# A change to a kernel

A Trainium2 kernel in raw Bass. Each change is traced through the code before it is run; then its result is given, and at the end why.

## The inputs

From the reference program:

~~~python
D_MODEL = 1024
BATCH = 1
SEQ = 256
DEPTH = 2
HEAD_DIM = 64
BRANCH_WIDTH = D_MODEL
N_BRANCH = 3
SSM_INNER = BRANCH_WIDTH
SSM_HEAD_DIM = 64
SSM_HEADS = SSM_INNER // SSM_HEAD_DIM
SSM_GROUPS = 4
SSM_HEADS_PER_GROUP = SSM_HEADS // SSM_GROUPS
SSM_STATE = 128
SSM_CONV_DIM = SSM_INNER + 2 * SSM_GROUPS * SSM_STATE
CONV_WIDTH = 4
SSD_CHUNK = 128
SWA_HEADS = BRANCH_WIDTH // HEAD_DIM
SWA_KV_HEADS = 4
SWA_GROUP = SWA_HEADS // SWA_KV_HEADS
SWA_WINDOW = 128
SWA_BLOCK = 128
FOX_HEADS = BRANCH_WIDTH // HEAD_DIM
FOX_BLOCK = 128
ROPE_THETA = 10000.0
NORM_EPS = 1e-6
IN_SIZES = (SSM_CONV_DIM, SSM_INNER, SSM_HEADS,
            SWA_HEADS * HEAD_DIM, SWA_KV_HEADS * HEAD_DIM, SWA_KV_HEADS * HEAD_DIM, BRANCH_WIDTH,
            FOX_HEADS * HEAD_DIM, FOX_HEADS * HEAD_DIM, FOX_HEADS * HEAD_DIM, FOX_HEADS, BRANCH_WIDTH,
            N_BRANCH * D_MODEL)
N_IN = sum(IN_SIZES)
DEPTH_2 = 1
MEM_LEN = 256
SSM_WIDTH = 512
SSM_GROUP = 16
SSM_STATE_2 = 64
def setup_inputs(seed=0):
    out = dict(first_inputs(seed))
    for name, value in second_inputs(seed + 1).items():
        if name != "x":
            out[name + "_2"] = value
    return out
def setup_inputs(seed=0):
    import zlib
    import numpy as np
    out = dict(_drawn_inputs(seed))
    spreads = {}
    factors = {'sinks': 3.731,
     'g_mem_2': 8.0,
     'lam_re_2': 64.0,
     'log_dt_2': 173.504,
     'c_im_2': 28.816,
     'g_q_2': 26.126,
     'g_k_2': 35.378,
     'g_qm_2': 6.594,
     'g_km_2': 7.961,
     'b_group_2': 52.976,
     'b_expert_2': 36.951,
     'lam_im_2': 8.0,
     'b_re_2': 8.0,
     'b_im_2': 8.0,
     'c_re_2': 8.0,
     'w_glu_2': 4.385,
     'g_ffn_2': 6.909}
    for name, (base, spread) in spreads.items():
        noise = np.random.default_rng([zlib.crc32(name.encode()), seed]).standard_normal(out[name].shape)
        drawn = base * np.exp(spread * noise) if base else spread * noise
        out[name] = __import__('jax').numpy.asarray(drawn.astype(out[name].dtype))
    for name, factor in factors.items():
        out[name] = (out[name] * factor).astype(out[name].dtype)
    return out
~~~

## The kernel

This version passes the check below. Parts that the changes do not touch are left out, as marked.

~~~python
from contextlib import ExitStack
from dataclasses import dataclass
import itertools
import numpy as np
import concourse.bass as bass
from concourse import mybir
F32 = mybir.dt.float32
F32R = mybir.dt.float32r
BF16 = mybir.dt.bfloat16
I32 = mybir.dt.int32
ALU = mybir.AluOpType
ACT = mybir.ActivationFunctionType
AX = mybir.AxisListType.X
ADD, SUB, MUL, MAX, MIN = ALU.add, ALU.subtract, ALU.mult, ALU.max, ALU.min
P = 128
D = 1024
S = 256
T = S // P
# ... lines 19 to 27 left out
CH = 512
# ... lines 29 to 40 left out
SG, SH, SN = 32, 16, 64
ST = SG * SN // P
# ... lines 43 to 50 stand in the diff
SLOT_QUARTERS = SLOTS // 256
LAST_START = [SLOTS - (P // 2 if paired else P) for paired in PAIRED]
UNITS_OF = 12
N_UNITS = UNITS_OF * BLOCKS
RING, LOOK = 8, 6
# ... lines 56 to 82 left out
def braid(main, **sides):
    for side, pieces in BRAID:
        next(sides[side])
        for _ in range(pieces):
# ... lines 87 to 100 left out
class Own:
# ... lines 102 to 104 left out
    def did(self, inst, sem=None, value=None):
        sem = self.sem if sem is None else sem
        if value is None:
            value = self.n.get(sem.name, 0) + 1
        self.n[sem.name] = value
        inst.then_inc(sem, 1)
        self.last = (sem, value)
# ... lines 112 to 152 left out
def build(nc, d, out):
    ctx = ExitStack()
    with ctx:
# ... lines 156 to 159 left out
        def over_tile(name, cols, tile, skip=0, dt=F32R):
            return nc.alloc_sbuf_tensor_at(name, [P, cols], dt, offset=starts[tile] + 4 * skip)
# ... lines 162 to 164 left out
        in_ident, in_consts, in_cols, in_rows, in_mem, in_pos = (sem("in_" + n) for n in ("ident", "consts", "cols", "rows", "mem", "pos"))
# ... lines 166 to 173 left out
        full = [sem(f"full{i}") for i in range(8)]
# ... lines 175 to 188 left out
        in_moe = [sem(f"in_moe{i}") for i in range(6)]
# ... lines 190 to 195 left out
        consts = sb("consts", 1280)
# ... lines 197 to 201 left out
        R = [sb(f"r{i}", T * D) for i in range(11)]
        w_raw = sb("w_raw", 6 * PK * CH)
        w_halves = [(sb(f"w_hi{i}", PK * CH, F32R), sb(f"w_lo{i}", PK * CH, F32R)) for i in range(4)]
        bias_rows = [sb(f"bias{i}", CH) for i in range(2)]
# ... lines 206 to 208 left out
        scratch = [sb(f"scratch{i}", CH) for i in range(4)]
# ... lines 210 to 213 left out
        selmask = sb("selected_mask", T * S, BF16)
        bank_all = ctx.enter_context(nc.psum_tensor("bank", [P, 8 * CH], F32))
        banks = [bank_all[:, i * CH:(i + 1) * CH] for i in range(8)]
        ident, upto, ones_gt = consts[:, 0:128], consts[:, 128:256], consts[:, 256:512]
        ones, above = consts[:, 256:384], consts[:, 384:512]
# ... lines 219 to 274 left out
        def split(tag, src, pair, n_k, ready=None, heads=None, col0=None, whole=False):
            scaled_splits[0] += col0 is not None and not whole
            return Split(tag, src, pair, n_k, ready, heads, col0, scaled_splits[0], whole)
        def cols_of(tag, w, c0, n, dst3, dcol, kind="plain", scale=None, lhs=hT, whole=False):
            got = []
            for o in range(0, n, CH):
                m = min(CH, n - o)
                got.append(Chunk((tag, o // CH), lhs, w[:, c0 + o:c0 + o + m], KD, m, kind,
                                 dst=lambda t, o=o, m=m: dst3[:, t, dcol + o:dcol + o + m], scale=scale, whole=whole))
            return got
        def mix_of(tag, y3, n_k, wg, wp, bias, first, lhs=None, **ready):
            whole = n_k < KD
            yk = lhs if lhs is not None else (y_all[:, 0:n_k, :],) if whole else tuple(a[:, 0:n_k, :] for a in yT)
            hk = (h_all,) if whole else hT
            sp = None if y3 is None else split(tag, y3, yk, n_k, whole=whole, **ready)
            got = []
            for i, n0 in enumerate(range(0, D, CH)):
                got.append(Chunk((tag, "gate", i), hk, wg[:, n0:n0 + CH], KD, CH, "gate", bias=None if bias is None else bias[:, n0:n0 + CH],
                                 split=sp if i == 0 else None, whole=whole))
                got.append(Chunk((tag, "branch", i), yk, wp[:, n0:n0 + CH], n_k, CH, "branch", first=first, needs=sp,
                                 dst=lambda t, n0=n0: m3[:, t, n0:n0 + CH], whole=whole))
            return got
        def out_of(tag, w, ready, whole=False, scale=None):
# ... lines 298 to 329 left out
        for l in range(LAYERS):
# ... lines 331 to 334 left out
            thin = Chunk(("narrow", l), hT, d["w_narrow"][l], KD, NARROW, "turned", dst=scratch[0][0:NARROW, 0:S], pk=KD)
# ... lines 336 to 348 left out
            L.append(e)
# ... lines 350 to 368 left out
        def gate_place(tag):
            if tag == "dsa":
                return lambda n, t: scratch[2 * n + t][:, :]
            tile = R[{"mem": 7, "ssm": 5}[tag]]
            return lambda n, t: tile[:, (2 * n + t) * CH:(2 * n + t + 1) * CH]
        def mix2(i, tag, y3, wup, lhs=None, first=False, **ready):
            yk, place = (y_all[:, 0:4, :],) if lhs is None else lhs, gate_place(tag)
            sp = None if y3 is None else split((tag, 2), y3, yk, 4, whole=True, **ready)
# ... lines 377 to 389 left out
        pieces = []
        def add_pieces(c):
            if c.pk == KD:
                pieces.append((c.src.rearrange("p (k n) -> p k n", k=KD), c.n, KD))
                return
            for k0 in range(0, c.n_k, PK):
                pieces.append((c.src[k0 * P:(k0 + PK) * P, :].rearrange("(k p) n -> p k n", p=P), c.n, PK))
# ... lines 397 to 402 left out
        n_halved = len(pieces)
# ... lines 404 to 406 left out
        def first_unit(x):
            return 0 if x == 0 else UNITS_OF * x - 4
        def units_in(x):
            return 8 if x == 0 else UNITS_OF if x < BLOCKS else 4
        def step_of(u):
            return (0, u) if u < 8 else (1 + (u - 8) // UNITS_OF, (u - 8) % UNITS_OF)
        def whole_unit(u):
            x, i = step_of(u)
            return PAIRED[x - 1] and x > 0 and i in ((8, 9) if x < BLOCKS else (0, 1))
        halved_units = [u for u in range(N_UNITS) if not whole_unit(u)]
        halved_before = list(itertools.accumulate((not whole_unit(u) for u in range(N_UNITS)), initial=0))
# ... lines 418 to 421 left out
            return hi[:, c:c + D], lo[:, c:c + D]
        def halves_due(u):
# ... lines 424 to 433 stand in the diff
        windows = [tuple(by_k(over_tile(f"window_{n}{i}", KD * P, *window_at[n, i])[:, :], KD) for n in ("hi", "lo")) for i in range(2)]
        def stationary(x):
# ... lines 436 to 448 left out
        slots = over_tile("slots", T * SLOTS, "scratch0")[:, :].rearrange("p (t s) -> p t s", t=T)
        router = by_k(R[1][:, 0:KD * (NGRP + EXP)], KD)
# ... lines 451 to 458 stand in the diff
        position = bias_rows[1][:, 240:244]
        start_f, before, beyond = (bias_rows[1][:, 248 + 36 * i:248 + 36 * i + BLOCKS] for i in range(3))
        key_col, rank_col, count_col, offset_col = (bias_rows[1][0:EXP, 460 + i:461 + i] for i in range(4))
        expert_i = bias_rows[1][:, 464:464 + BLOCKS].bitcast(I32)
        offset_all, count_all = (scratch[2][:, 224 + 36 * i:224 + 36 * i + BLOCKS] for i in range(2))
        order_cols = scratch[2][0:EXP, 0:EXP + 3 * BLOCKS]
        ahead, ahead_count = scratch[2][0:EXP, 160:192], scratch[2][0:EXP, 192:224]
        position_i = bias_rows[1][:, 376:380].bitcast(I32)
        start_i = bias_rows[1][:, 384:384 + BLOCKS].bitcast(I32)
        row_i = bias_rows[1][:, 424:424 + BLOCKS].bitcast(I32)
        unit_row, lane, index_row = consts[:, 1088:1216], consts[:, 1267:1268], consts[:, 1218:1250]
        counting, stacked = consts[:, CH:2 * CH], consts[:, CH:CH + P // 2]
# ... lines 471 to 473 left out
        def halves(n):
            hi, lo = w_halves[n % 4]
            _, cols, k = pieces[n]
            return tuple(a[:, 0:k * cols].rearrange("p (k n) -> p k n", k=k) for a in (hi, lo))
        def raw_of(n):
            c = (n % 6) * PK * CH
            _, cols, k = pieces[n]
            return w_raw[:, c:c + k * cols].rearrange("p (k n) -> p k n", k=k)
        acc, used_at, last_pv = {}, {}, {}
# ... lines 483 to 492 left out
        def tensor_program(e):
# ... lines 494 to 507 left out
            def transposes(key, blocks, width=4, first=0):
                for g, b0 in enumerate(range(0, len(blocks), width), first):
# ... lines 510 to 512 left out
                    done.then_inc(full[b], 1)
            def blocks_of(y3, n_k):
                return [y3[:, t, k * P:(k + 1) * P] for t in range(T) for k in range(n_k)]
            def do_split(s):
                if s.ready is not None and not s.by_columns:
                    e.wait_ge(*s.ready)
                w = width_of(s)
                for g, _, k in groups_of(s):
                    t = g % T if s.by_columns else g * w // s.n_k
                    if s.heads is not None:
# ... lines 523 to 528 left out
            def await_split(s, group=None):
                if group is not None:
                    await_drained(("split", s.tag, group))
                elif s.col0 is None or s.whole:
# ... lines 533 to 550 left out
            def used(n, inst):
                inst.then_inc(w_used, 1)
                n_used[0] += 1
                used_at[n] = (w_used, n_used[0])
            def dense(chunks):
                for c in chunks:
                    if c.split is not None:
                        do_split(c.split)
                    by_columns = c.needs is not None and c.needs.by_columns
                    if c.needs is not None:
                        await_split(c.needs, 1 if by_columns else None)
                    if c.out == "turned":
# ... lines 563 to 566 left out
                        done.then_inc(full[b], 1)
                        used_at[n] = (full[b], acc[(c.name, 0)][1])
                        yield
                        continue
                    if c.whole:
                        mine = []
                        for i in range(T * c.n_k // PK):
# ... lines 574 to 576 left out
                            if t == 0:
                                mine.append(whole_piece())
# ... lines 579 to 584 left out
                            if k0 + PK == c.n_k:
                                done.then_inc(full[b], 1)
                                used_at[n] = (full[b], acc[(c.name, t)][1])
                            elif t == T - 1:
# ... lines 589 to 593 left out
                    if c.bias is not None:
                        slot = n_bias[0] % 2
                        n_bias[0] += 1
                        e.wait_ge(in_bias[slot], 16 * ((n_bias[0] + 1) // 2))
                        for t, (b, bank) in enumerate(got):
                            done = e.matmul(bank[:, 0:c.n], inverse[:, t * P:(t + 1) * P], bias_halves[slot][:, 0:c.n], start=True, stop=False)
                        done.then_inc(bias_used, 1)
                    for k0 in range(0, c.n_k, c.pk):
                        if c.halved is not None and k0 in (0, 4):
# ... lines 603 to 607 left out
                        for t, (b, bank) in enumerate(got):
                            for k in range(PK):
                                kk = k0 + k
                                done = product(bank[:, 0:c.n], tuple(a[:, kk, t * P:(t + 1) * P] for a in c.lhs), (hi[:, k, :], lo[:, k, :]),
                                               kk == 0 and c.bias is None, kk == c.n_k - 1)
                            if ends:
                                done.then_inc(full[b], 1)
# ... lines 615 to 619 left out
            def attention(tag, units, heads, dv, keys_of, products, rest, v_of, p_buf, pT_buf):
                per_bank = min(CH // dv, heads)
                filled = {}
                for i in range(len(units) + 2):
                    if i < len(units):
# ... lines 625 to 630 left out
                        for j in range(2):
                            last[j].then_inc(full[got[j][0]], 1)
                    if 1 <= i <= len(units):
# ... lines 634 to 641 left out
                        done.then_inc(full[b], 1)
                    if i >= 2:
# ... lines 644 to 647 left out
                        for j in range(2):
# ... lines 649 to 660 left out
                            if filled[g] == per_bank:
                                done.then_inc(full[b], 1)
                    yield
            def mamba(l):
                for half in range(2):
                    await_drained((((f"xbc{half}", l), 1), 1))
                    transposes(("raw", l, half), blocks_of(xbc[half], KD))
                    if half == 0:
# ... lines 669 to 672 left out
                        done.then_inc(full[b], 1)
# ... lines 674 to 683 left out
                e.matmul(bank[:, 16:32], upto, adt[:, 1, :], start=True, stop=True).then_inc(full[b], 1)
# ... lines 685 to 687 left out
                for g in range(0, GROUPS, 2):
# ... lines 689 to 691 left out
                    done.then_inc(full[b], 1)
                yield
                for t in range(T):
# ... lines 695 to 697 left out
                    done.then_inc(full[b], 1)
                yield
                todo = [(t, g) for t in range(T) for g in range(GROUPS)]
                for n in range(len(todo) + 1):
                    if n < len(todo):
# ... lines 703 to 707 left out
                        done.then_inc(full[b], 1)
                    if n >= 1:
# ... lines 710 to 719 left out
                        done.then_inc(full[b], 1)
# ... lines 721 to 743 left out
            def forget(l):
# ... lines 745 to 752 left out
                done.then_inc(full[b], 1)
# ... lines 754 to 800 left out
            def sparse():
# ... lines 802 to 806 left out
                for t in range(T):
                    for par in range(2):
# ... lines 809 to 812 left out
                        done.then_inc(full[b], 1)
# ... lines 814 to 818 left out
                def masks(h, t, dst):
                    return e.matmul(dst, idbf[:, :], selmask[:, t * S:(t + 1) * S], start=False, stop=True)
# ... lines 821 to 833 left out
            def ssm():
# ... lines 835 to 837 left out
                def inputs(u):
                    k, j2 = divmod(u, 2)
                    e.wait_ge(in_b[k % 2], 32 * (k // 2 + 1))
                    for w in range(2):
# ... lines 842 to 844 left out
                        done.then_inc(full[b], 1)
                def outputs(k):
# ... lines 847 to 853 left out
                    done.then_inc(full[b], 1)
# ... lines 855 to 867 left out
                for k in range(0, 4, 2):
# ... lines 869 to 872 left out
                    done.then_inc(full[b], 1)
# ... lines 874 to 878 left out
            def route_quarter(q):
# ... lines 880 to 886 left out
                if q == 3:
                    done.then_inc(full[b], 1)
# ... lines 889 to 899 left out
            def moe():
                gate_up, down, turned, chosen_banks, misc = Banks([0, 1]), Banks([2, 3]), Banks([4]), Banks([5, 6]), Banks([7])
                route_quarter(2)
                turn_quarter(3)
                route_quarter(3)
# ... lines 905 to 917 stand in the diff
                def select(q, f, ring=chosen_banks):
                    i, half = divmod(f, 2)
# ... lines 920 to 924 left out
                    done.then_inc(full[b], 1)
                def turn_hidden(x):
# ... lines 927 to 939 left out
                    done.then_inc(full[b], 1)
# ... lines 941 to 947 left out
                for x in range(BLOCKS + 1):
                    for i in range(units_in(x)):
                        u = first_unit(x) + i
# ... lines 951 to 960 left out
                        if i == units_in(x) - 4 and x:
                            await_drained(("hid", x - 1))
# ... lines 963 to 969 stand in the diff
                        else:
# ... lines 971 to 981 left out
                            else:
                                k = i % 4
                                for n, (b, bank) in enumerate(got):
# ... lines 985 to 990 left out
                                    done = product(bank[:, :], tuple(a[:, k * P:(k + 1) * P] for a in hid_t[(x - 1) % 2]),
# ... lines 992 to 998 stand in the diff
            for l in range(LAYERS):
# ... lines 1000 to 1019 left out
        def vector_program(v):
# ... lines 1021 to 1023 left out
            def await_full(key):
                b, n = acc[key]
                v.wait_ge(full[b], n)
# ... lines 1027 to 1032 left out
            def ts(out_, a, s1, s2, op0, op1=None, sem=None, value=None):
                o.did(v.tensor_scalar(out_, a, s1, s2, op0) if op1 is None else v.tensor_scalar(out_, a, s1, s2, op0, op1), sem, value)
            def stt(out_, a, s1, b, op0, op1, sem=None, value=None):
                o.did(v.scalar_tensor_tensor(out_, a, s1, b, op0, op1), sem, value)
            def rsqrt(r, x, scale, tmp, by=None):
                var, guess = (var_made, rs_guess) if by is None else by
                ts(x, x, scale, EPS, MUL, ADD, var)
                v.wait_ge(guess, nx(guess))
                for _ in range(1 if by is None else 2):
# ... lines 1042 to 1060 left out
            def split_half(s, half):
                for j in range(T):
# ... lines 1063 to 1066 left out
                    tt(by_k(scratch[2 + j][:, :], 4), by_k(bank[:, :], 4), bc(small_cols[:, s.col0 + 4 * half:s.col0 + 4 * half + 4], P), MUL, drained[b], n)
                for j in range(T):
                    hi, lo = (a[:, 4 * half:4 * half + 4, j * P:(j + 1) * P] for a in s.pair)
                    v.wait_ge(half_made, nx(half_made))
                    tt(lo, by_k(scratch[2 + j][:, :], 4), hi.bitcast(F32), SUB, split_made)
# ... lines 1072 to 1083 left out
            def do_split(s):
                groups = list(groups_of(s))
                w = width_of(s)
                if s.whole:
                    for g, (dst,), k in groups if s.col0 is not None else ():
# ... lines 1089 to 1091 left out
                if s.col0 is None:
# ... lines 1093 to 1097 left out
                for g in range(len(groups) + 1):
                    if g < len(groups):
# ... lines 1100 to 1103 left out
                        tt(by_k(scratch[2 + g % 2][:, 0:w * P], w), by_k(bank[:, 0:w * P], w), bc(small_cols[:, s.col0 + k:s.col0 + k + w], P), MUL, drained[b], n)
                    if g:
                        hi, lo = groups[g - 1][1]
                        v.wait_ge(half_made, nx(half_made))
                        tt(lo, by_k(scratch[2 + (g - 1) % 2][:, 0:w * P], w), hi.bitcast(F32), SUB, split_made)
            def evict(c, tiles):
                for t in tiles if c.out != "turned" else ():
                    if c.out == "silu":
                        e_t = scratch[n_silu[0] % 2]
# ... lines 1113 to 1116 left out
                    elif c.out == "branch" and c.whole:
# ... lines 1118 to 1126 left out
                    elif c.out == "branch":
                        await_drained(((c.name[0], "gate", c.name[2]), t))
                        b, n, bank = await_full((c.name, t))
                        if c.first:
                            stt(c.dst(t), scratch[2 + t][:, :], 1.0, bank[:, :], ADD, MUL, drained[b], n)
                        else:
                            stt(scratch[2 + t][:, :], scratch[2 + t][:, :], 1.0, bank[:, :], ADD, MUL, drained[b], n)
                            o.prev()
                            tt(c.dst(t), c.dst(t), scratch[2 + t][:, :], ADD, merged_ready)
                    elif c.out == "residual":
# ... lines 1137 to 1142 left out
            def feed(upto):
                while n_fed[0] <= min(upto, n_halved - 1):
# ... lines 1145 to 1180 left out
            def mamba(l):
# ... lines 1182 to 1184 left out
                offset = small_cols[:, col["conv_b"]:col["conv_b"] + 16]
# ... lines 1186 to 1466 left out
            def sparse():
# ... lines 1468 to 1504 left out
                for t in range(T):
# ... lines 1506 to 1536 left out
                    ts(selmask[:, t * S:(t + 1) * S], isc, -1.0, -NEG, ADD, MUL, sel_ready)
# ... lines 1538 to 1634 left out
            def first_of_highest(x, m, top, hot, key):
                order = consts[:, 1056:1056 + m].unsqueeze(1).to_broadcast([P, T, m])
# ... lines 1637 to 1646 left out
            def low_half(n):
                v.wait_ge(m_hi, n + 1)
                hi, lo = unit_halves(n)
                tt(lo, unit_raw(halved_units[n]), hi.bitcast(F32), SUB, m_lo)
# ... lines 1651 to 1655 left out
            def bridge():
                yield
# ... lines 1658 to 1663 stand in the diff
                gain_quarter(1)
                yield
                gain_quarter(2)
                yield
            def route():
# ... lines 1669 to 1696 left out
                over_groups(second, h2)
                tt(hot1, hot1, hot2, ADD)
                o.prev()
                over_groups(chosen, h1)
# ... lines 1701 to 1707 stand in the diff
                stt(key, total, 64.0, key, MUL, ADD)
                stt(key_col, total_col, 64.0, lane[0:EXP, :], MUL, ADD)
# ... lines 1710 to 1718 left out
                for i, col in enumerate((lane[0:EXP, :], count_col)):
                    ts(order_cols[:, EXP + i * BLOCKS:EXP + (i + 1) * BLOCKS], block_rank[0:EXP, :], rank_col, col, ALU.is_equal, MUL, order_in)
# ... lines 1721 to 1727 stand in the diff
                o.prev()
                tt(tok(place), tok(bank[:, 0:T * EXP]), offset.unsqueeze(1).to_broadcast([P, T, EXP]), ADD, drained[b], n)
                tt(count_all, by_rank[:, EXP + BLOCKS:EXP + 2 * BLOCKS], block_skip, SUB)
                tt(offset_all, by_rank[:, EXP + 2 * BLOCKS:EXP + 3 * BLOCKS], block_skip, ADD, drained[bo], no)
                o.prev()
                tt(placed, both, place.unsqueeze(1).to_broadcast([P, 2, T * EXP]), MUL)
# ... lines 1734 to 1746 left out
            def starts():
                tt(start_f, offset_all, block_last, MIN)
                o.prev()
                o.did(v.tensor_copy(start_i, start_f), starts_ready)
                tt(before, offset_all, start_f, SUB)
                o.prev()
                tt(beyond, before, count_all, ADD)
# ... lines 1754 to 1761 left out
            def low_quarter(q):
                half, t = QUARTERS[q]
                dst, src = quarter_of(q)
                v.wait_ge(ht_hi_made, q + 1)
                stt(dst[1], src, row_r[:, t:t + 1], dst[0].bitcast(F32), MUL, SUB, ht_lo_made)
# ... lines 1767 to 1785 left out
            def move_window(x):
# ... lines 1787 to 1790 left out
                start = v.value_load(start_i[0:1, x:x + 1], min_val=0, max_val=LAST_START[x])
                if x >= 2:
                    v.wait_ge(m_used, first_unit(x - 2) + 8)
                v.tensor_copy(window_parts(x)[1], xs[1][:, :, bass.DynSlice(start, SLOTS - LAST_START[x])]).then_inc(window_lo, 1)
            def moe():
# ... lines 1796 to 1822 stand in the diff
                            v.wait_ge(drained[bg], ng)
                            bu, nu = acc[("up", y)]
                            v.wait_ge(m_used, first_unit(y) + 8)
# ... lines 1826 to 1829 left out
                        if x and i == (3 if x < BLOCKS else 0):
# ... lines 1831 to 1833 left out
                            if PAIRED[x - 1]:
                                whole, part = hid_whole[(x - 1) % 2], hid_part[(x - 1) % 2]
                                o.did(v.tensor_tensor(whole, gate_t[(x - 1) % 2], bank[:, FF // 2:FF], MUL), drained[b], n)
# ... lines 1837 to 1842 stand in the diff
                            tt(part[1], whole[:, P:2 * P], part[0].bitcast(F32), SUB, hid_halves)
# ... lines 1844 to 1850 stand in the diff
                            move_window(x + 1)
                        if (x, i) == (1, 5):
# ... lines 1853 to 1863 left out
            def first(l):
# ... lines 1865 to 1871 left out
                if l == 0:
                    v.wait_ge(in_ident, 16)
                    v.wait_ge(in_consts, 16)
                    o.did(v.tensor_copy(maskbf[:, 0:3 * P], consts[:, 512:896]))
                    o.did(v.tensor_copy(picks[:, :], consts[:, 1250:1267]))
# ... lines 1877 to 1910 left out
        def scalar_program(a):
# ... lines 1912 to 1915 left out
            def await_full(key):
                b, n = acc[key]
                a.wait_ge(full[b], n)
# ... lines 1919 to 1922 left out
            def feed(upto):
                while n_fed[0] <= min(upto, n_halved - 1):
# ... lines 1925 to 1927 left out
                    if n >= 4:
                        a.wait_ge(*used_at[n - 4])
# ... lines 1930 to 1945 left out
            def split_half(s, half):
                for j in range(T):
                    await_drained(("split", s.tag, 2 * half + j))
                    a.copy(s.pair[0][:, 4 * half:4 * half + 4, j * P:(j + 1) * P], by_k(scratch[2 + j][:, :], 4)).then_inc(half_made, 1)
            def do_split(s):
                w = width_of(s)
                if s.whole:
                    for g, (dst,), k in groups_of(s) if s.col0 is None else ():
                        b, bank = await_full(("split", s.tag, g))
                        if s.scale is None:
# ... lines 1956 to 1959 left out
                for g, (hi, lo), k in groups_of(s):
                    if s.col0 is None:
                        b, bank = await_full(("split", s.tag, g))
                        a.copy(hi, by_k(bank[:, 0:w * P], w)).then_inc(half_made, 1)
                    else:
                        await_drained(("split", s.tag, g))
                        a.copy(hi, by_k(scratch[2 + g % 2][:, 0:w * P], w)).then_inc(half_made, 1)
            def evict(c, tiles):
# ... lines 1968 to 1973 left out
                for t in tiles:
                    if c.out == "plain":
# ... lines 1976 to 1978 left out
                        else:
                            by = row_r if c.scale is None else row_q
                            a.mul(c.dst(t), bank[:, 0:c.n], by[:, t:t + 1]).then_inc(drained[b], 1)
                    elif c.out == "silu":
# ... lines 1983 to 1985 left out
                        a.activation(scratch[len(silus) % 2][:, 0:c.n], bank[:, 0:c.n], ACT.Tanh, scale=row_h[:, t:t + 1]).then_inc(tanh_made, 1)
                        silus.append((c.name, t))
                    elif c.out == "gate" and c.whole:
                        b, bank = await_full((c.name, t))
                        a.activation(c.dst(t), bank[:, :], ACT.Tanh, scale=0.5).then_inc(drained[b], 1)
                    elif c.out == "gate":
                        if gate_free[t] is not None:
                            a.wait_ge(*gate_free[t])
                        if t == 0 and c.split is not None and c.split.col0 is not None and not c.split.whole:
                            a.wait_ge(split_made, 4 * c.split.order)
                        b, bank = await_full((c.name, t))
                        a.activation(scratch[2 + t][:, :], bank[:, :], ACT.Tanh, scale=row_h[:, t:t + 1]).then_inc(drained[b], 1)
# ... lines 1998 to 2183 left out
            def move_window(x):
# ... lines 2185 to 2188 left out
                start = a.value_load(start_i[0:1, x:x + 1], min_val=0, max_val=LAST_START[x])
                if x >= 2:
                    a.wait_ge(m_used, first_unit(x - 2) + 8)
# ... lines 2192 to 2198 stand in the diff
                    await_full(("router",))
                a.copy(unit_halves(n)[0], unit_raw(u)).then_inc(m_hi, 1)
# ... lines 2201 to 2223 left out
            def moe():
                square_quarter(3).then_inc(squares_summed, 1)
                a.wait_ge(token_factor, 1)
# ... lines 2227 to 2234 stand in the diff
                    for i in range(units_in(x)):
                        u = first_unit(x) + i
# ... lines 2237 to 2250 left out
                        for n in halves_due(u):
                            high_half(n)
                        if x and PAIRED[x - 1] and i == (4 if x < BLOCKS else 0):
                            await_drained(("hid", x - 1))
                            a.copy(hid_part[(x - 1) % 2][0], hid_whole[(x - 1) % 2][:, P:2 * P]).then_inc(hid_product, 1)
# ... lines 2256 to 2262 stand in the diff
                            move_window(x + 1)
                        if x < BLOCKS and i == 5:
                            b, n = acc[("gate", x)]
                            a.wait_ge(m_used, first_unit(x) + 4)
# ... lines 2267 to 2325 left out
        def pool_program(g):
# ... lines 2327 to 2340 left out
            def gate_biases(upto):
                every = [c for l in range(LAYERS) for c in L[l]["forget"] + L[l]["last"] if c.bias is not None]
                for c in every[n_bias[0]:upto]:
# ... lines 2344 to 2348 left out
            def scale_quarter(k):
                c0, c1 = quarter_mats(k)[2:4]
                tmc = [r[:, :].rearrange("p (i c) -> p i c", i=4) for r in bias_rows]
# ... lines 2352 to 2364 left out
            def braided():
                g.wait_ge(bias_used, sum(c.bias is not None for e in L for c in e["forget"] + e["last"]))
# ... lines 2367 to 2393 left out
            for l in range(LAYERS):
                per = len([c for c in L[l]["forget"] + L[l]["last"] if c.bias is not None])
# ... lines 2396 to 2405 left out
        def sync_program(s):
            n_piece, n_fed = [0], [0]
            def feed(upto):
                while n_fed[0] <= min(upto, len(pieces) - 1):
                    n = n_fed[0]
                    n_fed[0] += 1
                    if n >= 6 + n_halved:
                        s.wait_ge(*used_at[n - 6])
                    elif n >= 6:
                        s.wait_ge(w_lo, n - 5)
                    s.dma_start(raw_of(n), pieces[n][0]).then_inc(in_raw[n % 6], 16)
# ... lines 2417 to 2445 left out
            def ssm():
                yield
                for u in range(8):
                    if u in (1, 3):
                        for w in range(2):
                            b, n = acc[("bu", u // 2, 1, w)]
                            s.wait_ge(full[b], n)
                        load_b(u // 2 + 2)
                    if u in (3, 5):
                        b, n = acc[("ys", (u - 3) // 2)]
                        s.wait_ge(full[b], n)
# ... lines 2457 to 2467 left out
            s.dma_start(ident, d["consts"][:, 0:P]).then_inc(in_ident, 16)
# ... lines 2469 to 2472 left out
            s.dma_start(consts[:, P:1280], d["consts"][:, P:1280]).then_inc(in_consts, 16)
# ... lines 2474 to 2487 left out
            s.wait_ge(full[b], n)
# ... lines 2489 to 2491 left out
                load_b(k)
                load_c(k)
# ... lines 2494 to 2511 stand in the diff
                wr = R[1][:, 0:KD * n_r].rearrange("p (k n) -> p k n", k=KD)
# ... lines 2513 to 2516 left out
                s.dma_start(counting, d["consts"][:, 1280:1280 + CH]).then_inc(in_counting, 16)
                s.dma_start(bias_rows[0][:, 0:3 * BLOCKS], d["consts"][:, 1280 + CH:1280 + CH + 3 * BLOCKS]).then_inc(in_blocks, 16)
                b, n = acc[("split", ("mem", 2), 1)]
                s.wait_ge(full[b], n)
# ... lines 2521 to 2533 stand in the diff
            s.wait_ge(stored, 16 * T)
def shape_constants():
# ... lines 2536 to 2559 left out
    c[:, 1280 + CH:] = BLOCK_RANK + BLOCK_SKIP + LAST_START
    return c
def kernel(**inputs):
# ... lines 2563 to 2568 left out
    def add(v):
        c0 = sum(x.shape[1] for x in cols)
        cols.append(v.reshape(-1, P).T)
        return c0
    for l in range(LAYERS):
# ... lines 2574 to 2576 left out
        at.append(e)
    e = {n: add(a[n + "_2"][0]) for n in ("g_mem", "g_mix", "g_ffn", "lam_re", "lam_im", "d_skip")}
    e["log_dt"] = add(np.repeat(a["log_dt_2"][0], SN))
    at.append(e)
    rows, rat = [], []
    def addr(v):
        r0 = sum(len(x) for x in rows)
        rows.append(v.reshape(-1))
        return r0
    for l in range(LAYERS):
        rat.append(addr(a["dt_bias"][l]))
# ... lines 2588 to 2592 left out
    rat.append(e)
# ... lines 2594 to 2603 left out
    arrays = {"x": a["x"][0], "w_in": a["w_in"], "w_proj": a["w_proj"], "w_out": a["w_out"],
              "consts": shape_constants(), "cols": np.concatenate(cols, 1), "rows": np.concatenate(rows)[None, :],
# ... lines 2606 to 2612 left out
    for n in ("w_mem_kv", "w_glu", "w_up_ssm", "w_up_dsa", "w_up_mem", "w_group", "w_expert", "w_gate", "w_up", "w_down"):
        arrays[n] = a[n + "_2"][0]
    feed, d = {}, {}
    for n, v in arrays.items():
        v = np.ascontiguousarray(v)
        feed["in_" + n] = v
        d[n] = nc.dram_tensor("in_" + n, v.shape, mybir.dt.from_np(v.dtype), kind="ExternalInput").ap()
    d["cols_at"], d["rows_at"] = at, rat
    d["gate_rows"] = nc.dram_tensor("gate_rows", (3, LAYERS * 3 * D), F32R, kind="Internal").ap()
    d["y_rows"] = nc.dram_tensor("y_rows", (2 * S, D), F32, kind="Internal").ap()
    out = nc.dram_tensor("out_x", (S, D), F32, kind="ExternalOutput").ap()
# ... lines 2624 to 2626 left out
~~~

## The check

Each version is built for the chip and then run in the instruction-level simulator with its race detector on. The run must end, and the outputs must be finite and agree with the reference within bounds. A version can fail by a data race, a semaphore race, a deadlock, NaN or inf, wrong values, a read of memory that it has not written, or a refusal by the build. The simulator fills memory that was never written with NaN and refuses most reads of bytes that still belong to an earlier tile.

## Change 1, to the kernel above

~~~diff
--- before.py
+++ after.py
@@ -43,8 +43,8 @@
 TOPK = min(256, S // 4)
 EXP, FF = 32, 512
 NGRP, EPG = 4, 8
-BLOCK_RANK = [0, 0, 1, 1, 2, 2] + list(range(3, EXP))
-BLOCK_SKIP = [0, P, 0, P, 0, P] + [0] * (EXP - 3)
+BLOCK_RANK = [0, 0, 1, 1, 2, 3, 4, 5, 6, 2] + list(range(7, EXP))
+BLOCK_SKIP = [0, P, 0, P, 0, 0, 0, 0, 0, P] + [0] * (EXP - 7)
 BLOCKS = len(BLOCK_RANK)
 PAIRED = [min(S, 2 * S // (r + 1)) - skip <= P // 2 for r, skip in zip(BLOCK_RANK, BLOCK_SKIP)]
 SLOTS = 2 * S
@@ -424,10 +424,13 @@
             return range(*(min(halved_before[u + i] + LOOK, len(halved_units)) for i in range(2)))
         def slot_of(i):
             return R[8 + i][:, :] if i < 3 else w_raw[:, (i - 3) * 2 * D:(i - 2) * 2 * D]
+        def load_of(u):
+            x, i = step_of(u)
+            return (i // 2, x) if x < BLOCKS and i < 8 else (4 + i % 4 // 2, x - 1)
         def unit_raw(u):
-            return slot_of((u // 2) % 6)[:, (u % 2) * D:(u % 2 + 1) * D]
+            return slot_of(load_of(u)[0])[:, (u % 2) * D:(u % 2 + 1) * D]
         def fill_steps(x):
-            return (3, 4, 5, 6, 7) if x == 0 else (1, 3, 5) if x == 1 else ()
+            return (6, 7) if x == 0 else (0, 1, 2, 3, 4, 5) if x == 1 else ()
         ht = [tok(over_tile(f"ht_{n}", T * D, f"r{2 + i}")[:, :]) for i, n in enumerate(("hi", "lo"))]
         xs = tuple(by_k(over_tile(f"xs_{n}", KD * SLOTS, f"r{4 + 2 * j}")[:, :], KD) for j, n in enumerate(("hi", "lo")))
         window_at = {("hi", 0): ("r2", 0), ("lo", 0): ("r2", D), ("hi", 1): ("scratch2", 0), ("lo", 1): ("r0", D)}
@@ -451,8 +454,10 @@
         gain_row = R[1][:, D:2 * D]
         block_rank, block_skip, block_last = (bias_rows[0][:, i * BLOCKS:(i + 1) * BLOCKS] for i in range(3))
         count, offset = bias_rows[0][:, 108:140], bias_rows[0][:, 140:172]
-        chosen, second = (bias_rows[0][:, 240 + 64 * i:304 + 64 * i] for i in range(2))
-        both = bias_rows[0][:, 240:368].rearrange("p (c e) -> p c e", c=2)
+        chosen_bf = nc.alloc_sbuf_tensor_at("chosen", [P, 2 * T * EXP], BF16, offset=starts["bias0"] + 4 * 240)
+        chosen, second = (chosen_bf[:, i * T * EXP:(i + 1) * T * EXP] for i in range(2))
+        upto_bf, ones_bf = selmask[:, 0:P], selmask[:, P:2 * P]
+        both = chosen_bf[:, :].rearrange("p (c e) -> p c e", c=2)
         place = bias_rows[0][:, 368:432]
         key = bias_rows[0][:, 432:464]
         placed = bias_rows[1][:, 112:240].rearrange("p (c e) -> p c e", c=2)
@@ -905,13 +910,13 @@
                 e.wait_ge(mask_ready, 1)
                 b, bank = take(misc, ("count",))
                 m0, m1 = chosen[:, 0:EXP], chosen[:, EXP:2 * EXP]
-                e.matmul(bank[:, 0:EXP], upto, m0, start=True, stop=True)
-                e.matmul(bank[:, EXP:2 * EXP], ones, m0, start=True, stop=False)
-                e.matmul(bank[:, EXP:2 * EXP], upto, m1, start=False, stop=True)
-                e.matmul(bank[:, 2 * EXP:3 * EXP], ones, m0, start=True, stop=False)
-                e.matmul(bank[:, 2 * EXP:3 * EXP], ones, m1, start=False, stop=True)
-                e.matmul(bank[0:EXP, 3 * EXP:3 * EXP + 1], m0, ones[:, 0:1], start=True, stop=False)
-                e.matmul(bank[0:EXP, 3 * EXP:3 * EXP + 1], m1, ones[:, 0:1], start=False, stop=True).then_inc(full[b], 1)
+                e.matmul(bank[:, 0:EXP], upto_bf, m0, start=True, stop=True)
+                e.matmul(bank[:, EXP:2 * EXP], ones_bf, m0, start=True, stop=False)
+                e.matmul(bank[:, EXP:2 * EXP], upto_bf, m1, start=False, stop=True)
+                e.matmul(bank[:, 2 * EXP:3 * EXP], ones_bf, m0, start=True, stop=False)
+                e.matmul(bank[:, 2 * EXP:3 * EXP], ones_bf, m1, start=False, stop=True)
+                e.matmul(bank[0:EXP, 3 * EXP:3 * EXP + 1], m0, ones_bf[:, 0:1], start=True, stop=False)
+                e.matmul(bank[0:EXP, 3 * EXP:3 * EXP + 1], m1, ones_bf[:, 0:1], start=False, stop=True).then_inc(full[b], 1)
                 e.wait_ge(order_in, 4)
                 b, bank = take(turned, ("order",))
                 e.matmul(bank[:, 0:EXP + 3 * BLOCKS], ones[0:EXP, :], order_cols, start=True, stop=True).then_inc(full[b], 1)
@@ -963,7 +968,7 @@
                             got = [take(down, ("down", x - 1, n)) for n in range(2)]
                         if whole_unit(u):
                             k, raw = i % 4, unit_raw(u)
-                            e.wait_ge(in_moe[(u // 2) % 6], 16 * (u // 12 + 1))
+                            e.wait_ge(in_moe[load_of(u)[0]], 16 * (load_of(u)[1] + 1))
                             for n, (b, bank) in enumerate(got):
                                 done = e.matmul(bank[0:P // 2, :], hid_whole[(x - 1) % 2][:, k * P // 2:(k + 1) * P // 2],
                                                 raw[:, n * CH:(n + 1) * CH], start=k == 0, stop=k == 3)
@@ -992,7 +997,7 @@
                                                    (hi[:, n * CH:(n + 1) * CH], lo[:, n * CH:(n + 1) * CH]), k == 0, k == 3)
                         done.then_inc(m_used, 1)
                         if i in fill_steps(x):
-                            f = 5 * x + fill_steps(x).index(i)
+                            f = 2 * x + fill_steps(x).index(i)
                             if f == 0:
                                 e.wait_ge(slots_ready, 2)
                             select(1, f)
@@ -1658,6 +1663,7 @@
                 v.wait_ge(in_router, 32)
                 g_ffn = small_cols[:, COLS2["g_ffn"]:COLS2["g_ffn"] + KD]
                 tt(router, router, bc(g_ffn, NGRP + EXP), MUL, router_ready)
+                o.did(v.tensor_copy(selmask[:, 0:2 * P], consts[:, P:3 * P]))
                 yield
                 v.wait_ge(in_gain, 16)
                 gain_quarter(0)
@@ -1701,7 +1707,6 @@
                 o.prev()
                 o.did(v.tensor_copy(key, index_row), mask_ready)
                 low_quarter(0)
-                low_quarter(1)
                 v.wait_ge(in_blocks, 16)
                 b, n, bank = await_full(("count",))
                 total, total_col = bank[:, T * EXP:(T + 1) * EXP], bank[0:EXP, 3 * EXP:3 * EXP + 1]
@@ -1721,7 +1726,7 @@
                 o.prev()
                 ts(order_cols[:, 0:EXP], ident[0:EXP, 0:EXP], offset_col, None, MUL, sem=order_in)
                 ts(order_cols[:, EXP + 2 * BLOCKS:EXP + 3 * BLOCKS], block_rank[0:EXP, :], rank_col, offset_col, ALU.is_equal, MUL, order_in)
-                low_quarter(2)
+                low_quarter(1)
                 bo, no, by_rank = await_full(("order",))
                 o.did(v.tensor_copy(expert_i, by_rank[:, EXP:EXP + BLOCKS]), order_ready)
                 o.did(v.tensor_copy(offset, by_rank[:, 0:EXP]))
@@ -1796,27 +1801,25 @@
                 route()
                 v.wait_ge(in_counting, 16)
                 slots_of(0)
+                low_quarter(2)
                 low_quarter(3)
                 fill(0, 1)
                 fill(0, 3)
                 low_half(0)
                 fill(0, 5)
+                low_half(1)
                 fill(0, 7)
-                low_half(1)
+                for n in range(2, LOOK):
+                    low_half(n)
                 slots_of(1)
                 tt(stacked, ident[:, 0:P // 2], ident[:, P // 2:P], ADD, stacked_made)
-                low_half(2)
                 starts()
-                for n in range(3, LOOK):
-                    low_half(n)
                 weighing = weights()
                 next(weighing)
                 late, halves_of = [], []
                 for x in range(BLOCKS + 1):
                     for i in range(units_in(x)):
                         u = first_unit(x) + i
-                        for n in halves_due(u):
-                            low_half(n)
                         y = x if i == 8 else 0 if (x, i) == (1, 0) else None
                         if y is not None and y < BLOCKS:
                             bg, ng = acc[("gate", y)]
@@ -1837,6 +1840,8 @@
                                 halves_of.append((x, whole, part))
                             else:
                                 tt(lo[:, :], bank[:, :], hi[:, :].bitcast(F32), SUB, drained[b], n)
+                        for n in halves_due(u):
+                            low_half(n)
                         if halves_of and (i == 5 or x == BLOCKS):
                             at, whole, part = halves_of.pop()
                             v.wait_ge(hid_product, sum(PAIRED[:at]))
@@ -1844,7 +1849,7 @@
                         if late and late[0][0] <= u:
                             fill(*late.pop(0)[1])
                         if i in fill_steps(x):
-                            f = 5 * x + fill_steps(x).index(i)
+                            f = 2 * x + fill_steps(x).index(i)
                             if f % 2:
                                 late.append((u + 1, (1, f)))
                         if i == (8 if x else 4) and x + 1 < BLOCKS:
@@ -2192,7 +2197,7 @@
                 a.copy(window_parts(x)[0], xs[0][:, :, bass.DynSlice(start, SLOTS - LAST_START[x])]).then_inc(window_hi, 1)
             def high_half(n):
                 u = halved_units[n]
-                a.wait_ge(in_moe[(u // 2) % 6], 16 * (u // 12 + 1))
+                a.wait_ge(in_moe[load_of(u)[0]], 16 * (load_of(u)[1] + 1))
                 if n >= RING:
                     a.wait_ge(m_used, halved_units[n - RING] + 1)
                 elif n == 0:
@@ -2227,8 +2232,10 @@
                 for q in range(len(QUARTERS)):
                     high_quarter(q)
                 for f in range(0, 8, 2):
+                    if f == 6:
+                        high_half(0)
                     fill(0, f)
-                for n in range(LOOK):
+                for n in range(1, LOOK):
                     high_half(n)
                 late = []
                 for x in range(BLOCKS + 1):
@@ -2256,7 +2263,7 @@
                         if late and late[0][0] <= u:
                             fill(*late.pop(0)[1])
                         if i in fill_steps(x):
-                            f = 5 * x + fill_steps(x).index(i)
+                            f = 2 * x + fill_steps(x).index(i)
                             if f % 2 == 0:
                                 late.append((u + 1, (1, f)))
                         if i == (8 if x else 4) and x + 1 < BLOCKS:
@@ -2494,18 +2501,16 @@
             run(dense(e2["u"]))
             braid(dense(e2["side"]), S=ssm(), C=idle(14), M=idle(8))
             run(dense(e2["memory"]))
-            n_load = [0]
-            def load_half(expert, kind, j):
-                n = n_load[0]
-                n_load[0] += 1
-                if n >= 6:
-                    u = 2 * (n - 6)
+            def load_half(expert, x, kind, j):
+                slot = 2 * ("w_gate", "w_up", "w_down").index(kind) + j
+                if x:
+                    u = first_unit(x - 1) + 2 * slot if slot < 4 else first_unit(x) + 8 + 2 * j
                     s.wait_ge(*((m_used, u + 2) if whole_unit(u) else (m_lo, halved_before[u + 2])))
-                elif n >= 3:
+                elif slot >= 3:
                     for r in range(2):
-                        s.wait_ge(*used_at[max(m for m in range(len(pieces)) if m % 6 == 2 * (n - 3) + r)])
+                        s.wait_ge(*used_at[max(m for m in range(len(pieces)) if m % 6 == 2 * (slot - 3) + r)])
                 source = d[kind][bass.DynSlice(expert, 1)].rearrange("e (p k) n -> p (e k n)", p=P)
-                s.dma_start(slot_of(n % 6), source[:, j * 2 * D:(j + 1) * 2 * D]).then_inc(in_moe[n % 6], 16)
+                s.dma_start(slot_of(slot), source[:, j * 2 * D:(j + 1) * 2 * D]).then_inc(in_moe[slot], 16)
             def bridge():
                 s.wait_ge(states_ready, 4)
                 n_r = NGRP + EXP
@@ -2521,13 +2526,21 @@
                 yield from idle(len(BRIDGE))
             weave(dense(e2["last"]), bridge(), n_pieces(e2["last"]), BRIDGE)
             s.wait_ge(order_ready, 1)
-            before_it = None
-            for x in range(BLOCKS + 1):
-                expert = s.value_load(expert_i[0:1, x:x + 1], min_val=0, max_val=EXP - 1) if x < BLOCKS else None
-                for y, kind in ((expert, "w_gate"), (expert, "w_up"), (before_it, "w_down")):
-                    for j in range(2 if y is not None else 0):
-                        load_half(y, kind, j)
-                before_it = expert
+            experts = []
+            def load_down(x, j, whole):
+                if 0 <= x < BLOCKS and whole == whole_unit(first_unit(x + 1) + (8 if x + 1 < BLOCKS else 0) + 2 * j):
+                    load_half(experts[x], x, "w_down", j)
+            for x in range(BLOCKS + 2):
+                if x < BLOCKS:
+                    experts.append(s.value_load(expert_i[0:1, x:x + 1], min_val=0, max_val=EXP - 1))
+                    load_half(experts[x], x, "w_gate", 0)
+                    load_half(experts[x], x, "w_gate", 1)
+                for j in range(2):
+                    load_down(x - 2, j, True)
+                    if x < BLOCKS:
+                        load_half(experts[x], x, "w_up", j)
+                for j in range(2):
+                    load_down(x - 1, j, False)
             for t in range(T):
                 s.wait_ge(x_final, t + 1)
                 s.dma_start(out[t * P:(t + 1) * P, :], x3[:, t, :]).then_inc(stored, 16)
~~~

### Trace

1. Hunks in order.
 - `BLOCK_RANK`/`BLOCK_SKIP`: the second block of rank 2 moves from index 5 to 9.
 - `load_of`, `unit_raw`, `fill_steps`: the raw-weight ring becomes fixed slots (gate 0,1; up 2,3; down 4,5). Second-half fills move to x=0 i=6,7 and x=1 i=0..5.
 - `chosen_bf` is bf16 over bias0. `upto_bf`/`ones_bf` live in `selmask`. The count matmuls use them.
 - Tensor: `in_moe` index and threshold, and `f = 2 * x + ...`.
 - Vector bridge: one added copy into `selmask`. `low_quarter(1)`, `(2)`, the early low halves and `halves_due` are reordered.
 - Scalar: `high_half` threshold, `high_half(0)` before `fill(0, 6)`, and `f`.
 - Sync: `load_half`, the `experts` list, `load_down` and the load order.

2. Blocks. The lists have 10 + 25 = 35 entries, as 6 + 29 did. `PAIRED`: ranks 0 and 1 give 128 or more. Rank 2 with skip 0 gives 170; ranks 3..6 give 128, 102, 85, 73. Index 9 gives 170 − 128 = 42, and rank 7 gives 64. Blocks 0..8 are unpaired and 9..34 paired. The expert, count and offset are selected by `ALU.is_equal` against `block_rank`, and `shape_constants` emits the same lists, so order does not alter coverage. `before` and `beyond` still bound each block.

3. Slot map. first_unit(x) = 12x − 4 is even, so `u % 2` is the half. x=0 i=0..7 gives slots 0,0,1,1,2,2,3,3. x=1 (u=8..19) i=8..11 gives `4 + i % 4 // 2` = 4,4,5,5 with block 0. x=35 i=0..3 gives 4,4,5,5 with block 34. Each slot receives one load per block, so 16 * (block + 1) is the right threshold.

4. Does a reload overwrite raw bytes still read? For gate/up of x, u = first_unit(x−1) + 2·slot is the old occupant. For down, u = first_unit(x) + 8 + 2j is down of x−1. If halved, `m_lo` at `halved_before[u + 2]` covers both low halves, which follow their high halves through `m_hi`. If whole, `m_used` at u+2 covers tensor's direct reads. j=0 covers i=8,9 (both whole or both halved); j=1 covers i=10,11 (always halved). Closed, and two loads of one slot are never in flight together on one `in_moe`.

5. First loads. x=0 uses slots 0..3. Slots 4 and 5 first load as down(0) in iteration x=1, through the `elif slot >= 3` wait on `used_at` for pieces with m % 6 = 2,3 and 4,5. Slots 0..2 lie in R[8..10] with no extra wait; the first three loads are the same transfers into the same tiles after `order_ready`.

6. Can the sync order deadlock? Iteration 1: gate(1) waits `m_lo` 2 and 4, up(1) waits 6 and 8. Vector makes six before its loop, and indices 6 and 7 at u=0,1, needing only up(0,1), already queued. down(0,0) is unit 16, whose half is due at u=10.
 Middle, d=15 paired: down(15,1) is queued at the end of iteration 16, waiting for the low halves of down(14,1), which are made around i=2,3 of step 15. down(15,0) is queued in iteration 17 after gate(17). gate(17) needs the low halves of gate(16), made six halves ahead, in step 15. Its own wait is `m_used` through i=9 of step 15. It is consumed at i=8 of step 16. up(17) then needs low halves of up(16), made by early step 16. No wait points forward.
 Boundary: down(9,0) loads in iteration 11; its predecessor down(8,0) is halved and loaded in iteration 9, so the `m_lo` arm is taken.
 End: iteration 35 loads down(33,0) and down(34,1); iteration 36 loads down(34,0) after `m_used` through step 34 i=9. Every down half is loaded exactly once, since the two `whole` calls are complementary.

7. Live registers. `experts` keeps the `value_load` results, and each is used up to two iterations later, where one was formerly used one later. Whether dropping the Python name ever released a register is not printed, and the Trainium skill does not say. This remains an uncertainty, not a finding.

8. bf16 operands. 2·T·EXP = 128 bf16 = 256 bytes, words 240..303 of bias0, inside the old 240..367 and below `place` at 368. Masks are 0/1 and the constants triangular or one, so bf16 is exact with fp32 PSUM sums. Both operands of each count matmul are now bf16. `both` times fp32 `place` is an elementwise multiply. `over_groups` is left out, so its operation into bf16 is not visible.

9. `selmask` write. Who orders it after tensor's `masks` reads? Those matmuls precede later tensor work whose banks vector evicts before the bridge; the Trainium skill states that matmuls complete in program order. The exact vector wait is in left-out lines. The source `consts[:, P:3 * P]` is upto and ones, outside `counting` at 512..1023. Is the copy visible to the count matmuls? It increments vector's own semaphore, later `o.prev()` calls in the route wait on higher values, and `mask_ready` comes after `o.prev()`. Closed for the read.

10. Fill prologue. Even f drains on scalar, odd on vector. `low_half(0)` follows `fill(0, 3)` and needs `high_half(0)`, which follows scalar `fill(0, 4)`. Select 4 needs no vector fill. `low_half(1)` follows `fill(0, 5)` and needs `fill(0, 6)`: select 6 needs no vector fill either. Highs 2..5 then need no vector fill. No cycle.

11. Second-half fills. x=0 gives f=0,1; x=1 gives f=2..7, eight in all. Scalar drains f=0,2,4,6 at u=7,9,11,13; vector drains f=1,3,5,7 at u=8,10,12,14. Select 4 at u=10 needs f=2, drained at scalar u=9, where high half 15 needs only `m_used` 8. Select 7 at u=13 needs f=5 at vector u=12, where high half 18 needs `m_used` 11. All end before `move_window(2)` at u=16. The last select stays at (1,5), and the final reader of r2, select 6 at (1,4), comes before it and before the reuse of r2 by window 0.

12. Delayed `low_quarter`. The mask, count and order chain printed does not consume ht low parts. `low_quarter(3)` already followed `slots_of(0)`; quarter 2 joins it. `order_cols` increments precede `low_quarter(1)`, so `order_in` 4 is reached without it. `starts()` still reads `offset_all` before window 1 covers scratch2 at (0,4).

13. `halves_due` after the hidden work. At i=3, halves through index u+5 exist instead of u+6, enough for tensor through i=8. `await_drained(("hid", x - 1))` stands at i=8, so vector starves no unit before it. At i=8 vector needs tensor only through i=7. At x=35 nothing remains due: only i=2,3 are halved.

14. Weighing. The riskiest new access is the late whole-down load into slot 4, closed by `s.wait_ge(*((m_used, u + 2) if whole_unit(u) else ...))` and tensor's `in_moe[load_of(u)[0]]` wait. The residual doubts are the unseen ordering before the `selmask` copy, `over_groups` into bf16, and register lifetime. The forecast is a pass.

Verdict before the run: it passes the check (chance of passing: 77 in 100).

### Result

The version failed with a data race.

~~~text
RaceCondition: Single-core race (core 0)
WRITE(window_hi1_70) without proper synchronization with prior op READ(scratch2) which is DVE instruction #1514, but this WRITE is only synchronized with DVE instructions through #1512.
Prior Instruction I-12726 : DVE TensorTensor wait:S[dve]>=802 out=[dt.float32@bias1_set+320:[[512, 128], [1, 35]]] in=[dt.float32@bias1_set+284:[[512, 128], [1, 35]], dt.float32@scratch2_set+260:[[512, 128], [1, 35]]] op=AluOpType.add  update:S[dve]++1
Current Instruction I-16499 : ACT TensorCopy out=[dt.float32r@window_hi1_70_set:[[1024, 128], [1, 1024]]] in=[dt.float32r@xs_hi_66_set:R[Activation_tmp_16502][[4096, 128], [512, 8], [1, 128]]]  update:S[window_hi_made]++1
~~~

## Trying a fix

`window_at` puts `window_hi1` over scratch2. The message's prior, DVE #1514, adds `before` at bias1+284 to `count_all` at scratch2+260: the last read of scratch2 in `starts()`. The copy marked `starts_ready`, which likely releases scalar's `move_window(1)`, stands two DVE operations earlier, matching #1512, so neither `before` nor `beyond` is covered. Formerly `fill_steps(0)` began at 3. Scalar drained second-half fill 0 at u=4, before `move_window(1)`; that fill followed unit 3, which needed `low_half(3)`, made after `starts()`. The change moved the fill to i=6 and `for n in range(2, LOOK)` before `starts()`, breaking that chain. One repair is to signal after the last scratch2 read. Reordering `starts()` keeps the new fill and half schedule. The first window over scratch2 is the only printed one at issue.

~~~diff
--- before.py
+++ after.py
@@ -1753,8 +1753,9 @@
                 tt(start_f, offset_all, block_last, MIN)
                 o.prev()
+                tt(before, offset_all, start_f, SUB)
+                o.prev()
+                tt(beyond, before, count_all, ADD)
+                o.prev()
                 o.did(v.tensor_copy(start_i, start_f), starts_ready)
-                tt(before, offset_all, start_f, SUB)
-                o.prev()
-                tt(beyond, before, count_all, ADD)
                 o.prev()
                 ts(before, before, lane, SKIP, ALU.is_gt, MUL)
~~~

The copy now waits for `beyond`, which waited for `before`, so `starts_ready` stands for every printed scratch2 read in `starts()`. Its count stays one, and a later `o.prev()` waits on the copy and through it on `beyond`. No new wait points at scalar or tensor, so no deadlock is added. The remaining risk is a left-out scratch2 reader, or a second fault in the load order or the `selmask` copy that this race hid. Chance of passing: 77 in 100.

The patched version passed the check.

The race is gone and the check passes; the patched version was not run on a chip. This cures the fault: `starts_ready` now follows both reads of scratch2, and the new fill and half schedule stays. The start values are published two operations later, so every window move waits for both. A separate semaphore raised after `beyond`, awaited by Scalar's `move_window(1)`, would be another place. Scalar's wait on `starts_ready` and tensor's waits on the low halves stand in left-out lines; the message's #1512 and the pass of the patched version fit them. The change's hunks were not tested singly.

## Why change 1 failed

The deciding rule comes from the message: the overwrite must be ordered after the last read of those bytes, not only after the value the writer needs. Before the change the drain of `fill(1, 0)` supplied that order. Afterwards nothing printed did: by (0,4) `high_half(10)` needs `m_used` 3 and the second half of gate(1), whose load waits `m_lo` 4, hence low halves 0..3, all made before `starts()`. The Trainium skill's architecture page calls unsynchronised concurrent access a real hazard, so a chip could compute `beyond` from window data.

The trace in hindsight. Step 12 went wrong: "`starts()` still reads `offset_all` before window 1 covers scratch2 at (0,4)." It met the right buffer and the right window, but quoted no wait, and it passed over `count_all`, which is read last. Asking what held Scalar at (0,4) would have led to the old fill chain and to both hunks that cut it.

Step 11 recorded the new fill units correctly, with Scalar's first at u=7, but checked them only for deadlock and window 2. It did not notice that no second-half Scalar fill is left before the window 1 move at u=4. Step 14 then named a different access as the riskiest. Its other doubts are not what the message reports, and the patched version passed with those lines unchanged.

To carry over. When work is moved, list which waits it carried for a later overwrite by another engine, and check that at least one chain of waits before the overwrite still starts after the last read of the overwritten bytes, not merely after the value the writer needs.
